# A change to a kernel

A Trainium2 kernel in raw Bass. Each change is traced through the code before it is run; then its result is given, and at the end why.

## The inputs

From the reference program:

~~~python
D_MODEL = 1024
BATCH = 1
SEQ = 256
DEPTH = 2
M_HEADS = 4
M_HEAD_DIM = 128
M_WIDTH = M_HEADS * M_HEAD_DIM
M_CONV = 4
M_CHUNK = 128
M_INIT = -1e30
ROPE_DIM = 64
ROPE_THETA = 10000.0
S_HEADS = 8
S_HEAD_DIM = ROPE_DIM
S_WIDTH = S_HEADS * S_HEAD_DIM
S_KV_RANK = 256
IDX_HEADS = 4
IDX_DIM = ROPE_DIM
IDX_TOPK_MAX = 256
S_QBLOCK = 64
DA_HEADS = 4
DA_HEAD_DIM = ROPE_DIM
DA_V_DIM = 2 * DA_HEAD_DIM
DA_WIDTH = DA_HEADS * DA_V_DIM
DA_QBLOCK = 128
N_BRANCH = 3
BRANCH_WIDTH = 512
FF_DIM = ((8 * D_MODEL + 3 * 256 - 1) // (3 * 256)) * 256
EPS = 1e-6
_SEG_SIZES = (
    2 * M_WIDTH,
    M_WIDTH,
    M_WIDTH,
    2 * M_HEADS,
    S_WIDTH,
    S_KV_RANK,
    IDX_HEADS * IDX_DIM,
    IDX_DIM,
    IDX_HEADS,
    2 * DA_HEADS * DA_HEAD_DIM,
    2 * DA_HEADS * DA_HEAD_DIM,
    DA_WIDTH,
    N_BRANCH * D_MODEL,
)
IN_COLS = sum(_SEG_SIZES)
RET_HEADS = 4
RET_QK_DIM = D_MODEL // RET_HEADS
RET_V_DIM = 2 * RET_QK_DIM
RET_V_TOTAL = RET_HEADS * RET_V_DIM
def setup_inputs(seed=0):
    out = dict(first_inputs(seed))
    for name, value in second_inputs(seed + 1).items():
        if name != "x":
            out[name + "_2"] = value
    return out
def setup_inputs(seed=0):
    import zlib
    import numpy as np
    out = dict(_drawn_inputs(seed))
    spreads = {}
    factors = {'b_gate': 2.691,
     'dsa_kv_norm_g': 3.349,
     'dsa_q_norm_g': 3.19,
     'dsa_k_norm_g': 8.0,
     'norm_ffn0_2': 3.4,
     'norm_final_2': 22.844,
     'norm_mix0_2': 4.488,
     'norm_mix1_2': 8.0,
     'norm_ffn1_2': 64.0}
    for name, (base, spread) in spreads.items():
        noise = np.random.default_rng([zlib.crc32(name.encode()), seed]).standard_normal(out[name].shape)
        drawn = base * np.exp(spread * noise) if base else spread * noise
        out[name] = __import__('jax').numpy.asarray(drawn.astype(out[name].dtype))
    for name, factor in factors.items():
        out[name] = (out[name] * factor).astype(out[name].dtype)
    return out
~~~

## The kernel

This version passes the check below. Parts that the changes do not touch are left out, as marked.

~~~python
import math
from contextlib import ExitStack
import numpy as np
import concourse.bass as bass
from concourse import mybir
F32 = mybir.dt.float32
F32R = mybir.dt.float32r
I32 = mybir.dt.int32
ALU = mybir.AluOpType
ACT = mybir.ActivationFunctionType
AX = mybir.AxisListType
P = 128
D = 1024
KT = D // P
SEQ = 256
TT = SEQ // P
DEPTH = 2
HALF = 512
# ... lines 19 to 27 left out
C_QK, C_V, C_O, C_IF = 0, 1024, 1536, 2048
C_SQ, C_CKV, C_IQ, C_IK, C_IW, C_DQ, C_DK, C_DV, C_G = 2056, 2568, 2824, 3080, 3144, 3148, 3660, 4172, 4684
IN_COLS = 7756
# ... lines 31 to 34 left out
UNIT = 2048
RING = 6
# ... lines 37 to 43 stand in the diff
GROUPS = D_FF // HALF
EXPERT_SPLIT = NE * 6 * GROUPS
ZF = TT * (IN_COLS - C_O)
ZW = IN_COLS - C_O
# ... lines 48 to 63 left out
        self.name, self.sem = name, sem
        self.marked, self.seen = 0, {}
    def tick(self, n=1):
        self.marked += n
        return n
class Engine:
    def __init__(self, eng, name, points):
        self.eng, self.name = eng, name
        self.points, self.at_point = points, {}
    def next(self, sig, n=1):
        sig.seen[self.name] = sig.seen.get(self.name, 0) + n
        return sig.seen[self.name]
# ... lines 76 to 80 left out
def build(nc, a, out):
    ctx = ExitStack()
    with ctx:
        def sb(name, shape, dt=F32):
            return ctx.enter_context(nc.sbuf_tensor(name, shape, dt))
        def signal(name):
            return Signal(name, ctx.enter_context(nc.semaphore(name)))
# ... lines 88 to 95 left out
        with ExitStack() as room:
            ring_low = room.enter_context(nc.sbuf_tensor("ring_low", [P, RING, UNIT], F32R))
        ring = sb("ring", [P, RING, UNIT])
# ... lines 99 to 101 left out
        with ExitStack() as room:
            ybuf_tmp_high = room.enter_context(nc.sbuf_tensor("ybuf_tmp_high", [P, 3 * 4 * SEQ + 4 * HALF], F32R))
# ... lines 104 to 113 left out
        hsum = sb("hsum", [P, 4, 80])
        kA, kB, kY = 0, 50, 66
# ... lines 116 to 130 left out
        with ExitStack() as room:
            oT_high = room.enter_context(nc.sbuf_tensor("oT_high", [P, 2 * KT, SEQ], F32R))
            xs_low = oT_high[:, 0:KT, :]
            xnT_low = oT_high[:, KT:2 * KT, :]
        xs = sb("xs", [P, TT, D])
        xnT = sb("xnT", [P, KT, SEQ])
        kv = xs
        with ExitStack() as mixers:
            def mx(name, shape):
                return mixers.enter_context(nc.sbuf_tensor(name, shape, F32))
# ... lines 141 to 153 left out
        with ExitStack() as ffns:
            def fx(name, shape, dt=F32R):
                return ffns.enter_context(nc.sbuf_tensor(name, shape, dt))
# ... lines 157 to 164 left out
        def overlay(name, skip, shape, dt=F32):
            with ExitStack() as room:
                if skip:
                    room.enter_context(nc.sbuf_tensor(name + "_skip", [P, skip // 4], F32))
                return room.enter_context(nc.sbuf_tensor(name, shape, dt))
        K = 1024
        xparts = overlay("xparts", 0, [P, 2, KT, SEQ], F32R)
        merged_parts = [overlay("merged_high", 4 * K, [P, KT, SEQ], F32R), overlay("merged_low", 16 * K, [P, KT, SEQ], F32R)]
        halves = overlay("halves", 24 * K, [P, HALVES, 2, UNIT // 2], F32R)
        rw = overlay("ret_weights", 16 * K, [P, RH, 384])
        rg = overlay("ret_gate", 56 * K, [P, RH, TT, HALF])
        oT_low = overlay("oT_low", 56 * K, [P, 2 * KT, SEQ], F32R)
        rv = overlay("ret_v", 72 * K, [P, TT, 4 * HALF])
        yparts = overlay("yparts", 56 * K, [P, 2, KT, SEQ], F32R)
        cC = overlay("conv_c", 72 * K, [P, KT, SEQ])
        cu = overlay("conv_u", 80 * K, [P, KT, SEQ])
        at_tile = 4 * ZW
# ... lines 182 to 194 stand in the diff
        def zc(tt, col, n):
            return zt[:, tt, col - C_O:col - C_O + n]
# ... lines 197 to 199 left out
        rk = xnT
# ... lines 201 to 203 left out
        ysb = xnT[:, :, :].rearrange("p (s k) t -> p s (k t)", s=2)
# ... lines 205 to 207 left out
        loaded = [signal(f"weights_loaded{i}") for i in range(RING)]
# ... lines 209 to 216 left out
        for_act = signal("bank_for_act")
        for_dve = signal("bank_for_dve")
        act_freed = signal("act_emptied")
# ... lines 220 to 222 left out
        half_low = signal("half_unit_low")
        low_made = signal("weights_low")
# ... lines 225 to 230 stand in the diff
        dve_step = signal("dve_step")
        setup_dve = signal("setup_by_dve")
# ... lines 233 to 263 left out
        out_dve = signal("output_ready")
        low_banks, unit_of_split = [], []
# ... lines 266 to 271 stand in the diff
            return w[r * 256:(r + 1) * 256, :].rearrange("(k p) c -> p k c", p=P)
        def place(n, shape):
            k, c = shape
            return ring[:, n % RING, 0:k * c].rearrange("p (k c) -> p k c", k=k)
        def place_split(m, shape):
            k, c = shape
            return [split[:, split_place(m), i, 0:k * c].rearrange("p (k c) -> p k c", k=k) for i in range(2)]
        def half_of(n, j, by_column):
            if by_column:
                return place(n, (KT, 256))[:, :, j * P:(j + 1) * P]
            return ring[:, n % RING, j * (UNIT // 2):(j + 1) * (UNIT // 2)]
        def half_place(h):
            return (h if h < LAYER_HALVES + RET_HALVES else h + 2) % HALVES
        def place_half(h, by_column):
            if h < LAYER_HALVES:
                whole = [late_halves[h % HALVES][:, i * (UNIT // 2):(i + 1) * (UNIT // 2)] for i in range(2)]
# ... lines 288 to 298 stand in the diff
        z_v, z_o = (C_V, 512), (C_O, 512)
        z_if_sq, z_ckv, z_index, z_dq, z_dk, z_dv = [(C_IF + 440 * i, min(440, C_G - C_IF - 440 * i)) for i in range(6)]
# ... lines 301 to 314 left out
        def _(eng):
# ... lines 316 to 325 left out
            place_free = {}
            def take(shape):
                n = issued[0]
                issued[0] += 1
                eng.wait_ge(loaded[n % RING].sem, 16 * (n // RING + 1))
                return place(n, shape)
            def take_split(shape):
                issued[0] += 1
                n_split[0] += 1
                unit_of_split.append(issued[0] - 1)
                unit_read.append((low_made, n_split[0]))
                eng.wait_ge(low_made.sem, n_split[0])
                return place_split(n_split[0] - 1, shape)
# ... lines 339 to 341 left out
            def take_half(j, by_column):
# ... lines 343 to 346 left out
                unit_of_half.append((issued[0] - 1, j, by_column))
                if len(half_free) <= h:
                    half_free.append(half_read[h - HALVES])
                if j == 1:
                    unit_read.append((half_low, h + 1))
                eng.wait_ge(half_low.sem, h + 1)
                return place_half(h, by_column)
# ... lines 354 to 367 stand in the diff
                half_read.append((sig or used, (sig or used).marked))
            def free_bank(b):
                for sig, token in last.pop(b, []):
                    eng.wait_ge(sig.sem, token)
            def fill(pool):
                i = turn.get(pool, 0)
# ... lines 374 to 377 left out
            def hand(ins, b, who):
                sig, banks = (for_act, act_banks) if who == "act" else (for_dve, dve_banks)
                ins.then_inc(sig.sem, sig.tick())
                banks.append(b)
                last[b] = [(act_freed if who == "act" else dve_freed, sig.marked)]
# ... lines 383 to 385 left out
            def mm(o, l, r, first, final, **kw):
                return nc.tensor.matmul(o, l, r, start=first, stop=final, **kw)
# ... lines 388 to 401 left out
            def mm3(o, l, r, first, final):
                mm(o, l(0), r(0), first, False)
                mm(o, l(0), r(1), False, False)
                return mm(o, l(1), r(0), False, final)
# ... lines 406 to 507 left out
            def xnT_wait():
                point("xnT")
                eng.wait_ge(act_freed.sem, pe.point("xnT", act_freed))
                eng.wait_ge(dve_freed.sem, pe.point("xnT", dve_freed))
            def xn_tile(k, tt):
                return xnT[:, k, tt * P:(tt + 1) * P]
            def chunk_tiles(n, bias=None):
                views = [take((4, n)), take((4, n))]
                for tt in range(TT):
                    b = fill(ALL)
                    if bias is not None:
                        mm(bank[b][:, 0:n], bias_row[:, bias:bias + 1].broadcast_to([P, P]), bias_parts[:, 0:n], True, False)
                    for k in range(KT):
                        ins = mm(bank[b][:, 0:n], xn_tile(k, tt), views[k // 4][:, k % 4, :],
                                 k == 0 and bias is None, k == KT - 1)
                    hand(ins, b, "act")
                    if tt == TT - 1:
                        read_by(for_act, 2)
                    yield
            def chunk(n):
                for _ in chunk_tiles(n):
# ... lines 529 to 531 left out
            def gate_part(i, k):
                return xnT_low[:, k, :] if i else gate_in_high[:, k, :]
            def split_chunk(n, part, bias=None):
                b = [fill(ALL) for _ in range(TT)]
                for u in range(2):
                    if bias is not None and u == 0:
                        for tt in range(TT):
                            mm(bank[b[tt]][:, 0:n], bias_row[:, bias:bias + 1].broadcast_to([P, P]), bias_parts[:, 0:n],
                               True, False)
                    w = take_column((4, n))
                    ins = []
# ... lines 543 to 549 stand in the diff
                        columns_done(used, 1)
                    else:
                        hand(ins[3], b[0], "act")
                        hand(ins[7], b[1], "act")
                        columns_done(for_act, 1)
                    yield
            def split_feature_major(who):
                w = [take_column((4, 512)) for _ in range(2)]
                for fp in range(2):
                    b = fill(ALL)
# ... lines 560 to 566 stand in the diff
            def feature_major(who, tiles=4):
                views = [take((4, 512)), take((4, 512))]
                for fp in range(2):
                    b = fill(ALL)
                    for f in range(2):
                        for k in range(KT):
                            c = (2 * fp + f) * P
                            ins = mm(bank[b][:, f * SEQ:(f + 1) * SEQ], views[k // 4][:, k % 4, c:c + P],
                                     xnT[:, k, :], k == 0, k == KT - 1)
                    hand(ins, b, who)
                read_by(for_act if who == "act" else for_dve, 2)
            def tiles(body, big):
                if big is None:
# ... lines 580 to 584 left out
            def gate_or_up(n, who, big=None, between=None):
                b = [fill(LOW), fill(LOW)]
                shape = (4, 512) if n == 512 else (8, 256)
# ... lines 588 to 670 left out
            def layer(li):
# ... lines 672 to 677 left out
                def columns(z_chunk, name=None, split=False):
                    if split:
                        for _ in split_chunk(z_chunk[1], mix_part):
# ... lines 681 to 683 left out
                    if name:
                        point(name)
# ... lines 686 to 692 stand in the diff
                        pass
                columns(z_ckv, "ckv", True)
# ... lines 695 to 700 left out
                w = take((2, 1024))
# ... lines 702 to 708 left out
                read_by(for_act, 1)
# ... lines 710 to 748 left out
                def turn_branch():
# ... lines 750 to 752 left out
                    point("branch")
# ... lines 754 to 756 left out
                def branch(br):
                    eng.wait_ge(act_freed.sem, pe.point("branch", act_freed))
                    views = [take((2, 1024)), take((2, 1024))]
                    for h in range(2):
                        for tt in range(TT):
# ... lines 762 to 764 left out
                            for k in range(4):
                                ins = mm(bank[b][:, :], yT[:, br, k, tt * P:(tt + 1) * P],
                                         views[k // 2][:, k % 2, h * HALF:(h + 1) * HALF], k == 0, k == 3)
                            hand(ins, b, "dve")
                    read_by(for_dve, 2)
                columns(z_o, "o")
                turn_heads(lambda tt, c: zc(tt, C_SQ + c, P), lambda tt, c: kv[:, tt, c:c + P])
                columns(z_dq, "dq")
# ... lines 773 to 791 stand in the diff
                    eng.wait_ge(act_freed.sem, pe.point("pT", act_freed))
                    for i, h in enumerate(hs):
# ... lines 794 to 799 left out
                point("dsa")
                mlstm_weights()
# ... lines 802 to 815 stand in the diff
                steps = [(0, 0), (1, 0), (1, 1)]
                def turn_diff(tt, jj):
# ... lines 818 to 821 left out
                next(between)
                next(between, None)
                half_free.append((for_act, for_act.marked))
# ... lines 825 to 994 left out
            def combine(big, ends=False):
# ... lines 996 to 1002 left out
                with eng.If(big):
                    for out in outs:
                        product(1, out, first=True, final=False)
                        product(0, out, first=False, final=True).then_inc(for_dve.sem, 1)
# ... lines 1007 to 1014 left out
            eng.wait_ge(x_low.sem, x_low.marked)
            for e in range(NE):
# ... lines 1017 to 1039 left out
                if e + 1 < NE:
                    eng.wait_ge(x_low.sem, x_low.marked)
            combine(big_before, True)
        @block.scalar
        def _(eng):
# ... lines 1045 to 1047 left out
            def A(out, in_, func, **kw):
                return nc.scalar.activation(out, in_, func, **kw)
            def take():
                eng.wait_ge(for_act.sem, act.next(for_act))
                nth[0] += 1
                return bank[act_banks[nth[0] - 1]]
# ... lines 1054 to 1057 left out
            def roots(o, i):
                eng.wait_ge(mean_sq.sem, act.next(mean_sq))
                A(o, i, ACT.Sqrt).then_inc(root.sem, root.tick())
# ... lines 1061 to 1091 left out
            def half_highs(count):
                for _ in range(count):
# ... lines 1094 to 1096 left out
                    eng.wait_ge(loaded[n % RING].sem, 16 * (n // RING + 1))
                    sig, value = half_free[h]
                    eng.wait_ge(sig.sem, value)
                    A(place_half(h, by_column)[0], half_of(n, j, by_column),
                      ACT.Copy).then_inc(half_high.sem, half_high.tick())
            nth_column = [0]
            def column_highs(count):
                for _ in range(count):
                    c = nth_column[0]
                    nth_column[0] += 1
                    n, size = unit_of_column[c]
# ... lines 1108 to 1115 stand in the diff
            def norm(gain, evacuate=None, order=BY_TILE):
                norm_root(order)
                eng.wait_ge(rstd_dve.sem, act.next(rstd_dve))
                A(xs[:, 1, :], x[:, 1, :], ACT.Copy, scale=xsum[:, 3, 1:2]).then_inc(xs_act.sem, xs_act.tick())
                if evacuate is None:
                    evac_features(gain, xnT, (0, 2))
# ... lines 1122 to 1124 left out
            def expert_high(units, first=dense_splits):
                for _ in range(units):
                    n, m = unit_of_split[nth_split[0]], nth_split[0]
                    nth_split[0] += 1
                    eng.wait_ge(loaded[n % RING].sem, 16 * (n // RING + 1))
                    if m - SPLITS >= first:
                        sig, value = split_read[m - SPLITS]
                        eng.wait_ge(sig.sem, value)
                    A(split[:, split_place(m), 0, :], ring[:, n % RING, :],
                      ACT.Copy).then_inc(high_act.sem, high_act.tick())
# ... lines 1135 to 1139 left out
            def hidden_high(n, late):
                for tt in (1, 0):
                    copy(hidden(0, late)[:, 0:n // P, tt * P:(tt + 1) * P],
                         view=lambda b: b[:, 0:n].rearrange("p (f t) -> p f t", t=P))
# ... lines 1144 to 1166 left out
            def experts_act():
                for e in range(NE):
# ... lines 1169 to 1181 left out
                    bs = [take() for _ in range(4)]
                    for i, b in enumerate(bs):
                        h = i % 2
                        A(ysb[:, 1 - i // 2, h * HALF:(h + 1) * HALF], b[:, :],
                          ACT.Copy).then_inc(act_freed.sem, act_freed.tick())
            def layer(li):
                norm(G_MIX + 8 * li, order=BY_TILE[2:] + BY_TILE[:2] if li else BY_TILE)
                eng.wait_ge(act_freed.sem, act.point("xnT", act_freed))
                eng.wait_ge(dve_freed.sem, act.point("xnT", dve_freed))
                for i in range(2):
                    A(mix_high[i][:, :, :], xnT[:, 4 * i:4 * i + 4, :], ACT.Copy).then_inc(mix_high_made.sem, mix_high_made.tick())
                column_highs(2)
                for c in range(4):
                    copy(cpad[:, 2 * c:2 * c + 2, 3:SEQ + 3], view=lambda b: b[:, :].rearrange("p (f t) -> p f t", f=2))
                    if c in (1, 3):
                        column_highs(2)
                def z_evac(col, n, func=ACT.Copy):
# ... lines 1199 to 1208 stand in the diff
                def turned_heads(first):
                    for w in (first, first + 1):
                        for half in range(2):
                            copy(hT4[:, w, 2 * half:2 * half + 2, :].rearrange("p f t -> p (f t)"))
# ... lines 1213 to 1219 stand in the diff
                            h += 8 * tt
                            s = pbuf[:, j, i * ns:(i + 1) * ns]
                            ins = A(s, s, ACT.Exp, bias=nmax[:, h:h + 1], accum_out=psum_row[:, 0, h:h + 1])
                        ins.then_inc(prob_act.sem, prob_act.tick())
                z_evac(*z_ckv)
                column_highs(2)
                for f in range(KT):
                    eng.wait_ge(conv_dve.sem, act.next(conv_dve))
                    A(mqkT[:, f, :], mqkT[:, f, :], ACT.Silu).then_inc(silu_act.sem, silu_act.tick())
# ... lines 1229 to 1231 left out
                z_evac(*z_index)
                z_evac(*z_if_sq)
# ... lines 1234 to 1241 left out
                A(f, f, ACT.Exp, scale=-1.0).then_inc(act_step.sem, act_step.tick())
                eng.wait_ge(act_step.sem, act.latest(act_step))
                A(f, f, ACT.Ln, bias=1.0).then_inc(logf_act.sem, logf_act.tick())
                roots(hsum[:, 2, kB:kY], hsum[:, 1, kB:kY])
                for tt in range(TT):
                    copy(v_ext[:, tt, :, 0:M_DH], view=lambda b: b[:, :].rearrange("p (h d) -> p h d", h=4))
                z_evac(*z_o, ACT.Sigmoid)
# ... lines 1249 to 1267 stand in the diff
                    eng.wait_ge(dve_freed.sem, act.point("exponents", dve_freed))
                    for s, c in enumerate((slice(0, SEQ), slice(SEQ, 384))):
# ... lines 1270 to 1283 stand in the diff
                        A(zc(tt, C_G + (4 + i) * HALF, HALF), b[:, :],
                          ACT.Sigmoid).then_inc(act_freed.sem, act_freed.tick())
# ... lines 1286 to 1290 left out
                roots(hsum[:, 2, kY:kY + 8], hsum[:, 1, kY:kY + 8])
                for half in range(2):
                    b = take()
                    ins = A(yT[:, 2, 2 * half:2 * half + 2, :].rearrange("p f t -> p (f t)"), b[:, :], ACT.Copy,
# ... lines 1295 to 1306 left out
            def setup():
# ... lines 1308 to 1313 left out
                A(lam[:, 1, :], lam[:, 0, :], ACT.Exp).then_inc(lam_act.sem, lam_act.tick())
# ... lines 1315 to 1326 left out
            def o_highs():
                for _ in range(2):
# ... lines 1329 to 1331 left out
                    A(oT_high[:, 2 * fp:2 * fp + 2, :].rearrange("p f t -> p (f t)"), b[:, :],
                      ACT.Copy).then_inc(act_freed.sem, act_freed.tick())
# ... lines 1334 to 1351 left out
            first = layer_splits * DEPTH
# ... lines 1353 to 1364 left out
            for c in range(4):
                half_highs(2)
                eng.wait_ge(dve_freed.sem, act.point("conv2 B", dve_freed))
                A(yparts[:, 0, 2 * c:2 * c + 2, :], cC[:, 2 * c:2 * c + 2, :],
                  ACT.Copy).then_inc(y_high.sem, y_high.tick())
# ... lines 1370 to 1380 left out
            A(rt2[:, 3, :], rt2[:, 2, :], ACT.Exp).then_inc(exp2_act.sem, exp2_act.tick())
# ... lines 1382 to 1386 left out
        def _(eng):
# ... lines 1388 to 1390 left out
            def take():
                eng.wait_ge(for_dve.sem, dve.next(for_dve))
                nth[0] += 1
                return bank[dve_banks[nth[0] - 1]]
# ... lines 1395 to 1443 left out
            def weights_low(units):
                for _ in range(units):
# ... lines 1446 to 1448 left out
                    V.tensor_tensor(split[:, split_place(m), 1, :], ring[:, n % RING, :],
                                    split[:, split_place(m), 0, :].bitcast(F32),
                                    ALU.subtract).then_inc(low_made.sem, low_made.tick())
            nth_half = [0]
            def half_lows(count):
                for _ in range(count):
# ... lines 1455 to 1457 left out
                    high, low = place_half(h, by_column)
                    eng.wait_ge(half_high.sem, h + 1)
                    V.tensor_tensor(low, half_of(n, j, by_column), high.bitcast(F32),
                                    ALU.subtract).then_inc(half_low.sem, half_low.tick())
# ... lines 1462 to 1465 left out
            def turned_low(kp):
# ... lines 1467 to 1469 left out
                high, low = (merged_parts[i][:, 2 * kp:2 * kp + 2, :].rearrange("p f t -> p (f t)") for i in range(2))
                V.tensor_tensor(low, b[:, :], high.bitcast(F32), ALU.subtract).then_inc(x_low.sem, 1)
# ... lines 1472 to 1493 left out
            def hidden_lows(n, late):
                eng.wait_ge(act_freed.sem, dve.point("turned", act_freed))
                for tt in (1, 0):
                    b = bank[low_banks[nth_low[0]]]
                    nth_low[0] += 1
                    high, low = (hidden(i, late)[:, 0:n // P, tt * P:(tt + 1) * P] for i in range(2))
                    V.tensor_tensor(low, b[:, 0:n].rearrange("p (f t) -> p f t", t=P), high.bitcast(F32),
                                    ALU.subtract).then_inc(hidden_low.sem, 1)
# ... lines 1502 to 1513 left out
            def experts_dve():
                for e in range(NE):
                    for i in range(GROUPS):
# ... lines 1517 to 1524 left out
                        if i == 0 and e + 1 < NE:
                            eng.wait_ge(for_act.sem, dve.point("put", act_freed))
# ... lines 1527 to 1557 left out
            def setup():
# ... lines 1559 to 1573 left out
                low = bias_parts[32:32 + DEPTH * 6, :]
                V.tensor_tensor(low, bstage[32:32 + DEPTH * 6, :], low.bitcast(F32),
                                ALU.subtract).then_inc(bias_made.sem, bias_made.tick())
# ... lines 1577 to 1593 left out
            def mlstm_scans():
# ... lines 1595 to 1597 left out
                then(V.scalar_tensor_tensor(f, f, 0.0, rowf[:, ROW_LOG, :], ALU.min, ALU.subtract))
                then(V.tensor_tensor_scan(total, one, f, 0.0, ALU.mult, ALU.add))
                then(V.tensor_tensor(key, i, total, ALU.subtract))
                then(V.tensor_tensor_scan(cm, one, key, NEG, ALU.mult, ALU.max))
                then(V.scalar_tensor_tensor(rowf[:, ROW_FLOOR, :], total, -1.0, cm, ALU.mult, ALU.subtract))
# ... lines 1603 to 1605 left out
            def column_lows(count):
                for _ in range(count):
                    c = nth_column[0]
# ... lines 1609 to 1617 stand in the diff
                    V.tensor_tensor(xs_low[:, 4 * i:4 * i + 4, :], xnT[:, 4 * i:4 * i + 4, :], mix_high[i][:, :, :].bitcast(F32),
                                    ALU.subtract)
            def convolve(li):
                for f in range(KT):
                    if f == 4:
                        column_lows(2)
                    if f == 6:
                        column_lows(2)
# ... lines 1626 to 1645 left out
            def mlstm_weights():
# ... lines 1647 to 1649 left out
                for h in range(M_HEADS):
# ... lines 1651 to 1654 left out
                    b = take()
# ... lines 1656 to 1659 left out
            def mlstm_values():
                eng.wait_ge(floor_act.sem, dve.next(floor_act))
                for h in range(M_HEADS):
                    b = take()
# ... lines 1664 to 1670 left out
                    then(V.reciprocal(r, d))
                    for tt in range(TT):
# ... lines 1673 to 1678 stand in the diff
                    ins = V.tensor_tensor(yb[:, tt, :], yb[:, tt, :], zc(tt, C_O, HALF), ALU.mult)
                ins.then_inc(yb_dve.sem, yb_dve.tick())
            def top_keys():
                for tt in range(TT):
                    n, o = (P, 0) if tt == 0 else (SEQ, P)
                    acc = idx[:, o:o + n]
                    for n_th, h in enumerate((0, 2, 1, 3)):
                        if h < 2:
                            b = take()
# ... lines 1688 to 1721 left out
            def layer(li):
# ... lines 1723 to 1727 left out
                column_lows(2)
                convolve(li)
                def z_heads(r, lo, hi):
                    return hsum[:, r, kA:kB].rearrange("p (t c) -> p t c", t=TT)[:, :, lo:hi]
                def z_sums(cols):
                    for tt in range(TT):
                        o = kA + 25 * tt
                        for i, (col, nh, w) in cols:
                            heads_sum(heads(zc(tt, col, nh * w), nh), nh, w, hsum[:, 0, o + 8 * i:o + 8 * i + nh])
# ... lines 1737 to 1739 left out
                def rope_from_z(col, i):
                    for tt in range(TT):
                        c = kA + 25 * tt + 8 * i
                        rope(zc(tt, col, 512), 8, tt, hsum[:, 3, c:c + 8], qk_gain[:, (0, 2, 3)[i], li, :],
                             done=rope_dve if tt else None)
# ... lines 1745 to 1756 stand in the diff
                for k in range(2):
                    g = G_KV + 2 * li + k
# ... lines 1759 to 1761 left out
                for tt in range(TT):
                    rope(zc(tt, C_IQ, 256), 4, tt, None, None)
                    both = tmp[:, 3, tt * P:(tt + 1) * P]
                    then(V.tensor_scalar(iw[:, tt, :], zc(tt, C_IW, IDX_HEADS), (IDX_HEADS * HD) ** -0.5, None, ALU.mult))
                    rope(zc(tt, C_IK, HD), 1, tt, None, None, dst=heads(both[:, 0:HD], 1))
# ... lines 1767 to 1772 left out
                rope_from_z(C_SQ, 0)
                mlstm_rows(li)
                eng.wait_ge(act_freed.sem, dve.point("kv", act_freed))
                for tt in range(TT):
                    heads_sum(heads(kv[:, tt, 0:HALF], 8), 8, HD, hsum[:, 0, kB + 8 * tt:kB + 8 * tt + 8])
                mean_squares(hsum[:, 1, kB:kY], hsum[:, 0, kB:kY], HD)
                then(inverse_root(hsum, slice(kB, kY)))
                for tt in range(TT):
                    rope(kv[:, tt, 0:HALF], 8, tt, hsum[:, 3, kB + 8 * tt:kB + 8 * tt + 8], qk_gain[:, 1, li, :],
# ... lines 1782 to 1785 left out
                eng.wait_ge(act_freed.sem, dve.point("dq", act_freed))
                z_sums(((1, (C_DQ, 8, HD)),))
# ... lines 1788 to 1803 stand in the diff
                        for tt in range(TT):
                            if br == 2 and (h, tt) == (1, 1):
                                turned_low(0)
                                turned_low(1)
                            b = take()
                            g = zc(tt, C_G + br * D + h * HALF, HALF)
                            m = xs[:, tt, h * HALF:(h + 1) * HALF]
                            if first:
                                emptied(V.tensor_tensor(m, b[:, :], g, ALU.mult))
                            else:
# ... lines 1814 to 1816 left out
                                if br == 0:
                                    then(ins)
# ... lines 1819 to 1831 stand in the diff
                then(V.reciprocal(psum_row[:, 1, :], psum_row[:, 0, :]))
                then(V.tensor_scalar(psum_row[:, 2, :], psum_row[:, 1, :], lam[:, 3, li:li + 1], None, ALU.mult))
                for n in range(8):
# ... lines 1835 to 1840 left out
                    then(V.tensor_scalar(t, pbuf[:, j + 1, cols], psum_row[:, 2, c + 1:c + 2], None, ALU.mult))
                    p = pbuf[:, j, cols]
# ... lines 1843 to 1850 stand in the diff
                eng.wait_ge(dve_freed.sem, dve.latest(dve_freed))
                out_norm().then_inc(yb_dve.sem, yb_dve.tick())
# ... lines 1853 to 1909 left out
            def o_lows(h):
                for fp in (2 * h, 2 * h + 1):
# ... lines 1912 to 1915 left out
                    V.tensor_tensor(oT_low[:, f, :].rearrange("p f t -> p (f t)"), b[:, :],
                                    oT_high[:, f, :].rearrange("p f t -> p (f t)").bitcast(F32),
                                    ALU.subtract).then_inc(x_low.sem, 1)
# ... lines 1919 to 1947 left out
            for c in range(4):
# ... lines 1949 to 1955 left out
                V.tensor_tensor(yparts[:, 1, pair, :], cC[:, pair, :], yparts[:, 0, pair, :].bitcast(F32),
                                ALU.subtract).then_inc(y_low.sem, y_low.tick())
# ... lines 1958 to 2016 left out
        def _(eng):
# ... lines 2018 to 2034 left out
            def stream(src, shape):
# ... lines 2036 to 2039 left out
                eng.dma_start(place(n, shape), src).then_inc(loaded[n % RING].sem, 16)
# ... lines 2041 to 2050 left out
            def ffn_stream(groups, wg, wu, wd):
                def part(w, c, width):
                    if width == 512:
                        columns(w, c)
                    else:
                        stream(w[:, c:c + width].rearrange("(k p) c -> p k c", p=P), (8, width))
                for i in range(len(groups) + 1):
                    if i < len(groups):
                        c, width = groups[i]
                        part(wg, c, width)
                        part(wu, c, width)
                    if i:
                        c, width = groups[i - 1]
                        rows_of(wd, width // 256, c // 256)
            for li in range(DEPTH):
                w_in = a["w_in"][li]
                def gates(branch):
                    for i in range(2):
                        columns(w_in, C_G + (2 * branch + i) * HALF)
                def branch(br):
# ... lines 2071 to 2106 left out
def tables():
# ... lines 2108 to 2114 left out
    for tt in range(TT):
# ... lines 2116 to 2121 left out
    row, col = np.arange(P)[:, None], np.arange(P)[None, :]
# ... lines 2123 to 2160 left out
~~~

## The check

Each version is built for the chip and then run in the instruction-level simulator with its race detector on. The run must end, and the outputs must be finite and agree with the reference within bounds. A version can fail by a data race, a semaphore race, a deadlock, NaN or inf, wrong values, a read of memory that it has not written, or a refusal by the build. The simulator fills memory that was never written with NaN and refuses most reads of bytes that still belong to an earlier tile. The race detector takes semaphore waits and drains, with what follows from them, as order. Queue order serves between TensorE's matmuls and transposes, except in the row-tile case below; on another engine it does not order a compute instruction's write after an earlier compute instruction's read, whatever the distance. It also counts as data races, when nothing orders them, two engines on one PSUM bank and 32-partition quadrant, reads included; two matmuls from different row tiles of one tiling mode into one bank and quadrant; and two Pool instructions in which different Q7 cores both read or both write the same 16 partitions, the cores being counted from each operand's start partition. A wait on an engine's compute instruction covers its earlier compute instructions. Most reads of SBUF or PSUM bytes last written under another tensor's name are refused, padding included.

## Change 1, to the kernel above

~~~diff
--- before.py
+++ after.py
@@ -37,7 +37,7 @@
 SPLITS = 4
 HALVES = 4
 LAYER_HALVES = DEPTH * KT
-LAYER_COLUMNS = 16
+LAYER_COLUMNS = 20
 RET_HALVES = 8 * 2 + 8 * 4 + 2 * KT
 EARLY = 4
 PARAMS = 6
@@ -182,13 +182,25 @@
         at_gates = 4 * (C_G - C_O)
         at_heads = 4 * (ZF + TT * M_HEADS * (M_DH + 1))
         at_pbuf = at_heads + 4 * (CP + KT * SEQ)
-        columns_high = [overlay("columns_high0", at_gates, [P, UNIT], F32R),
-                        overlay("columns_high1", at_tile + at_gates, [P, UNIT], F32R),
-                        overlay("columns_high2", at_pbuf + 4 * 3 * HALF, [P, UNIT], F32R), ybuf_tmp_high[:, 0:UNIT]]
+        z_high = overlay("z_high", 0, [P, TT, ZW], F32R)
         mix_high = [overlay(f"mix_high{i}", i * at_tile + at_gates + 4 * UNIT, [P, KT // 2, SEQ], F32R) for i in range(TT)]
-        gates_high = [overlay("gates_high0", 4 * (C_IF - C_O), [P, UNIT], F32R),
-                      overlay("gates_high1", at_tile + 4 * (C_IF - C_O), [P, UNIT], F32R),
-                      overlay("gates_high2", at_heads + 4 * UNIT, [P, UNIT], F32R)]
+        def in_tile(tt, col):
+            return z_high[:, tt, col - C_O:col - C_O + UNIT], {(tt, col, 0), (tt, col, 1)}
+        def in_tiles(col):
+            c = col - C_O
+            return z_high[:, :, c:c + UNIT // 2], {(tt, at, i) for tt in range(TT) for at, i in
+                                                   {C_G: ((C_G, 0),), C_IF: ((C_IF, 0),)}.get(col, ((col, 0),))}
+        def outside(name, at, view=None):
+            return (overlay(name, at, [P, UNIT], F32R)[:, :] if view is None else view), {name}
+        probs_room = outside("columns_high2", at_pbuf + 4 * 3 * HALF)
+        rows_room = outside("rows", 0, ybuf_tmp_high[:, 0:UNIT])
+        heads_room = outside("gates_high2", at_heads + 4 * UNIT)
+        first, second = [in_tile(tt, C_G) for tt in range(TT)]
+        dead, also_dead = [in_tile(tt, C_IF) for tt in range(TT)]
+        both_dead, branch0, branch2 = in_tiles(C_IF), in_tiles(C_G), in_tiles(C_G + 2 * D)
+        homes = [first, second, probs_room, rows_room, first, second, probs_room, rows_room,
+                 both_dead, branch0, branch2, both_dead,
+                 dead, also_dead, branch2, dead, also_dead, branch2, heads_room, dead]
         gate_in_high = overlay("gate_in_high", at_heads, [P, KT, SEQ], F32R)
         bank = [ctx.enter_context(nc.psum_tensor(f"bank{i}", [P, HALF], F32)) for i in range(8)]
         zt = z[:, :].rearrange("p (t c) -> p t c", t=TT)
@@ -225,6 +237,7 @@
         column_high = signal("column_unit_high")
         column_low = signal("column_unit_low")
         mix_high_made = signal("mixer_inputs_high")
+        gate_low = signal("gate_inputs_low")
         x_low = signal("inputs_low")
         hidden_low = signal("hidden_low")
         act_step = signal("act_step")
@@ -266,6 +279,7 @@
         act_banks, dve_banks, points, unit_read, split_read = [], [], {}, [], []
         unit_of_half, half_read, half_free = [], [], []
         unit_of_column, column_read, column_free = [], [], []
+        input_read = []
         def unit_k(w, col, n, kh):
             return w[kh * HALF:(kh + 1) * HALF, col:col + n].rearrange("(k p) c -> p k c", p=P)
         def unit_r(w, r):
@@ -288,11 +302,19 @@
             else:
                 whole = [halves[:, half_place(h), i, :] for i in range(2)]
             return [w.rearrange("p (k c) -> p k c", k=KT) for w in whole] if by_column else whole
-        def column_place(c):
-            i = c % LAYER_COLUMNS
-            if i < 8:
-                return columns_high[i % 4]
-            return gates_high[2 if i == 14 else 0 if i == 15 else i % 2]
+        def column_place(c, size=UNIT):
+            n = unit_of_column[c][0] % RING
+            high = homes[c % LAYER_COLUMNS][0]
+            flat = len(high.shape) == 2
+            views = [ring[:, n, 0:size], ring_low[:, n, 0:size]]
+            if flat:
+                return high[:, 0:size], *views
+            return high, *[v.rearrange("p (t c) -> p t c", t=TT) for v in views]
+        def column_tiles(c, width):
+            high, _, low = column_place(c)
+            if len(high.shape) == 2:
+                return [lambda k, v=v: v[:, k * width:(k + 1) * width] for v in (high, low)]
+            return [lambda k, v=v: v[:, k // 2, k % 2 * width:(k % 2 + 1) * width] for v in (high, low)]
         def group_units(i, groups):
             up = (2 if groups[i][1] == HALF else 1) if i < len(groups) else 0
             return up, groups[i - 1][1] // 256 if i else 0
@@ -354,14 +376,13 @@
             def take_column(shape):
                 n, c = issued[0], len(unit_of_column)
                 issued[0] += 1
-                i = c % LAYER_COLUMNS
-                before = {14: [], 15: [c - 3]}.get(i, [c - 4] if 4 <= i < 8 else [c - 2] if i > 9 else [])
-                column_free.append([column_read[j] for j in before] + place_free.pop(i, []))
                 k, width = shape
                 unit_of_column.append((n, k * width))
+                i = c % LAYER_COLUMNS
+                before = [j for j in range(i) if homes[j][1] & homes[i][1]][-2:]
+                column_free.append([column_read[c - i + j] for j in before] + place_free.pop(i, []))
                 eng.wait_ge(column_low.sem, c + 1)
-                whole = (column_place(c)[:, 0:k * width], ring_low[:, n % RING, 0:k * width])
-                return [v.rearrange("p (k c) -> p k c", k=k) for v in whole]
+                return column_tiles(c, width)
             def half_done(ins=None, sig=None):
                 if ins is not None:
                     ins.then_inc(used.sem, used.tick())
@@ -543,7 +564,7 @@
                     for tt in range(TT):
                         c = slice(tt * P, (tt + 1) * P)
                         for k in range(4 * u, 4 * u + 4):
-                            ins.append(mm3(bank[b[tt]][:, 0:n], lambda i: part(i, k)[:, c], lambda i: w[i][:, k % 4, :],
+                            ins.append(mm3(bank[b[tt]][:, 0:n], lambda i: part(i, k)[:, c], lambda i: w[i](k % 4),
                                            k == 0 and bias is None, k == KT - 1))
                     if u == 0:
                         ins[-1].then_inc(used.sem, used.tick())
@@ -560,7 +581,7 @@
                     for f in range(2):
                         for k in range(KT):
                             c = (2 * fp + f) * P
-                            ins = mm3(bank[b][:, f * SEQ:(f + 1) * SEQ], lambda i: w[k // 4][i][:, k % 4, c:c + P],
+                            ins = mm3(bank[b][:, f * SEQ:(f + 1) * SEQ], lambda i: w[k // 4][i](k % 4)[:, c:c + P],
                                       lambda i: mix_part(i, k), k == 0, k == KT - 1)
                     hand(ins, b, who)
                 columns_done(for_act, 2)
@@ -686,7 +707,7 @@
                 def gate_tiles(branch):
                     for i in range(2):
                         b = 6 * li + 2 * branch + i
-                        yield from (chunk_tiles(512, bias=b) if branch == 1 else split_chunk(512, gate_part, bias=b))
+                        yield from split_chunk(512, gate_part, bias=b)
                     point("gates")
                 def gates(branch):
                     for _ in gate_tiles(branch):
@@ -773,19 +794,23 @@
                 head_scores(0)
                 columns(z_dk, "dk")
                 columns(z_dv, "dv")
+                input_read.append(for_act.marked)
                 def turn_probs(j):
                     eng.wait_ge(prob_act.sem, 12 * li + j + 1)
                     transposes(lambda i: pbuf[:, j, i * P:(i + 1) * P], 4, "act")
                     point("pT")
                 eng.wait_ge(bias_made.sem, 1)
                 between = gate_tiles(1)
-                next(between)
                 turn_probs(0)
                 for j in range(6):
                     tt, _, hs = score_bank(j)
                     if j < 5:
                         turn_probs(j + 1)
-                    if j < 4:
+                    if j == 1:
+                        eng.wait_ge(gate_low.sem, pe.next(gate_low))
+                    if 0 < j < 5:
+                        next(between)
+                    if j == 4:
                         next(between, None)
                     if j in (0, 2):
                         bo = fill(ALL)
@@ -802,14 +827,14 @@
                 eng.wait_ge(dve_freed.sem, pe.point("dsa", dve_freed))
                 turn_branch()
                 turn_heads(lambda tt, c: zc(tt, C_DQ + c, P), lambda tt, c: zc(tt, C_DK + c, P))
-                place_free[8] = place_free[9] = [(for_act, for_act.marked)]
+                place_free[12] = place_free[13] = [(for_act, for_act.marked)]
                 branch(1)
                 mlstm_values()
                 gates(0)
                 eng.wait_ge(yb_dve.sem, pe.next(yb_dve))
                 turn_branch()
                 head_scores(2)
-                place_free[14] = [(for_dve, for_dve.marked)]
+                place_free[18] = [(for_dve, for_dve.marked)]
                 between = gate_tiles(2)
                 for _ in range(3):
                     next(between)
@@ -1108,8 +1133,8 @@
                     eng.wait_ge(loaded[n % RING].sem, 16 * (n // RING + 1))
                     for sig, value in column_free[c]:
                         eng.wait_ge(sig.sem, value)
-                    A(column_place(c)[:, 0:size], ring[:, n % RING, 0:size],
-                      ACT.Copy).then_inc(column_high.sem, column_high.tick())
+                    high, whole, _ = column_place(c, size)
+                    A(high, whole, ACT.Copy).then_inc(column_high.sem, column_high.tick())
             def input_highs(gain):
                 half_highs(2)
                 highs(gain, xparts)
@@ -1199,10 +1224,6 @@
                     for tt in range(TT):
                         b = take()
                         A(zc(tt, col, n), b[:, 0:n], func).then_inc(act_freed.sem, act_freed.tick())
-                def gates(branch):
-                    for i in range(2):
-                        column_highs(2)
-                        z_evac(C_G + (2 * branch + i) * HALF, HALF, ACT.Sigmoid)
                 def head_roots(lo, hi):
                     o, i = (hsum[:, r, kA:kB].rearrange("p (t c) -> p t c", t=TT)[:, :, lo:hi] for r in (2, 1))
                     roots(o, i)
@@ -1213,7 +1234,7 @@
                 def exps(highs_at=None):
                     for j in range(6):
                         if j == highs_at:
-                            column_highs(1)
+                            column_highs(2)
                         tt, ns, hs = score_bank(j)
                         eng.wait_ge(score_dve.sem, act.next(score_dve))
                         for i, h in enumerate(hs):
@@ -1249,19 +1270,19 @@
                 turned_heads(0)
                 z_evac(*z_dq)
                 exps()
+                A(gate_in_high[:, :, :], xnT[:, :, :], ACT.Copy).then_inc(mix_high_made.sem, mix_high_made.tick())
+                column_highs(1)
                 z_evac(*z_dk)
+                column_highs(1)
                 head_roots(8, 24)
+                column_highs(1)
                 z_evac(*z_dv)
-                tile = iter([(0, 0), (1, 0), (0, 1), (1, 1)])
-                def gate_tile():
-                    tt, i = next(tile)
-                    b = take()
-                    A(zc(tt, C_G + (2 + i) * HALF, HALF), b[:, :], ACT.Sigmoid).then_inc(act_freed.sem, act_freed.tick())
-                gate_tile()
                 for j in range(6):
                     copy(pT[:, j % 2, :])
-                    if 0 < j < 4:
-                        gate_tile()
+                    if j == 2:
+                        column_highs(1)
+                    if j in (3, 5):
+                        z_evac(C_G + (2 + j // 5) * HALF, HALF, ACT.Sigmoid)
                 eng.wait_ge(dve_freed.sem, act.point("floor", dve_freed))
                 A(floor[:, 1, :], floor[:, 0, :], ACT.Exp).then_inc(floor_act.sem, floor_act.tick())
                 for h in range(M_HEADS):
@@ -1270,14 +1291,14 @@
                         ins = A(pbuf[:, h, c], pbuf[:, h, c], ACT.Exp, bias=floor[:, 4, 4 * s + h:4 * s + h + 1])
                     ins.then_inc(decay_act.sem, decay_act.tick())
                 evac_features(None, yT[:, 1, :, :], (0, 1))
-                A(gate_in_high[:, :, :], xnT[:, :, :], ACT.Copy).then_inc(mix_high_made.sem, mix_high_made.tick())
                 turned_heads(2)
+                column_highs(4)
+                z_evac(C_G, HALF, ACT.Sigmoid)
+                roots(hsum[:, 2, kY:kY + 8], hsum[:, 1, kY:kY + 8])
                 column_highs(2)
-                roots(hsum[:, 2, kY:kY + 8], hsum[:, 1, kY:kY + 8])
-                gates(0)
+                z_evac(C_G + HALF, HALF, ACT.Sigmoid)
                 evac_features(G_MN + 4 * li, yT[:, 0, :, :], (0, 1))
-                exps(highs_at=3)
-                column_highs(1)
+                exps(highs_at=1)
                 def last_gates(tts, i):
                     for tt in tts:
                         b = take()
@@ -1609,9 +1630,8 @@
                     nth_column[0] += 1
                     n, size = unit_of_column[c]
                     eng.wait_ge(column_high.sem, c + 1)
-                    V.tensor_tensor(ring_low[:, n % RING, 0:size], ring[:, n % RING, 0:size],
-                                    column_place(c)[:, 0:size].bitcast(F32),
-                                    ALU.subtract).then_inc(column_low.sem, column_low.tick())
+                    high, whole, low = column_place(c, size)
+                    V.tensor_tensor(low, whole, high.bitcast(F32), ALU.subtract).then_inc(column_low.sem, column_low.tick())
             def mix_lows():
                 for i in range(2):
                     eng.wait_ge(mix_high_made.sem, dve.next(mix_high_made))
@@ -1673,6 +1693,7 @@
                         ins = V.tensor_scalar(yb[:, tt, h * P:(h + 1) * P], nd[:, tt, 0:128], r[:, tt:tt + 1], None,
                                               ALU.mult)
                     emptied(ins)
+                column_lows(1)
                 then(out_norm())
                 eng.wait_ge(act_freed.sem, dve.point("o", act_freed))
                 for tt in range(TT):
@@ -1745,12 +1766,12 @@
                 eng.wait_ge(act_freed.sem, dve.point("ckv", act_freed))
                 z_sums(((3, (C_CKV, 1, 256)),))
                 mean_squares(z_heads(1, 24, 25), z_heads(0, 24, 25), KV_RANK)
+                column_lows(2)
                 z_inverse(24, 25)
                 for tt in range(TT):
                     c = kA + 25 * tt + 24
                     ins = V.tensor_scalar(yb[:, tt, 0:256], zc(tt, C_CKV, 256), hsum[:, 3, c:c + 1], None, ALU.mult)
                 ins.then_inc(kvn_dve.sem, kvn_dve.tick())
-                column_lows(2)
                 if li == 0:
                     setup()
                 b = take()
@@ -1788,16 +1809,25 @@
                 eng.wait_ge(act_freed.sem, dve.point("dk", act_freed))
                 z_sums(((2, (C_DK, 8, HD)),))
                 mean_squares(z_heads(1, 8, 24), z_heads(0, 8, 24), HD)
+                column_lows(1)
                 z_inverse(8, 24)
+                column_lows(2)
+                eng.wait_ge(mix_high_made.sem, dve.next(mix_high_made))
+                eng.wait_ge(for_act.sem, input_read[li])
+                V.tensor_tensor(xnT_low, xnT[:, :, :], gate_in_high[:, :, :].bitcast(F32),
+                                ALU.subtract).then_inc(gate_low.sem, gate_low.tick())
                 rope_from_z(C_DQ, 1)
-                rope_from_z(C_DK, 2)
                 eng.wait_ge(prob_act.sem, 12 * li + 6)
                 then(V.reciprocal(psum_row[:, 1, :], psum_row[:, 0, :]))
-                for tt in range(TT):
+                def attended(tt):
                     b = take()
                     ins = V.tensor_tensor(heads(yb[:, tt, :], 8), heads(b[:, :], 8), bc(psum_row[:, 1, 8 * tt:8 * tt + 8], HD),
                                           ALU.mult)
                     ins.then_inc(dve_freed.sem, dve_freed.tick())
+                column_lows(1)
+                attended(0)
+                rope_from_z(C_DK, 2)
+                attended(1)
                 def merge(br, first):
                     eng.wait_ge(act_freed.sem, dve.point("gates", act_freed))
                     for h in range(2):
@@ -1819,13 +1849,11 @@
                                 elif tt == TT - 1:
                                     ins.then_inc(mrg_dve.sem, mrg_dve.tick())
                 mlstm_weights()
-                eng.wait_ge(mix_high_made.sem, dve.next(mix_high_made))
-                V.tensor_tensor(xnT_low, xnT[:, :, :], gate_in_high[:, :, :].bitcast(F32), ALU.subtract)
                 column_lows(1)
                 merge(1, True)
-                column_lows(1)
+                column_lows(2)
                 mlstm_values()
-                column_lows(3)
+                column_lows(2)
                 scores(lambda tt: const[:, K_DIAG:K_DIAG + P] if tt == 0 else causal2)
                 column_lows(2)
                 eng.wait_ge(prob_act.sem, 12 * li + 12)
@@ -1843,8 +1871,6 @@
                     ins = V.scalar_tensor_tensor(p, p, psum_row[:, 1, c:c + 1], t, ALU.mult, ALU.add)
                     if n in (3, 5, 7):
                         ins.then_inc(diff_dve.sem, diff_dve.tick())
-                    if n == 3:
-                        column_lows(1)
                 for tt in range(TT):
                     b = take()
                     V.tensor_copy(yb[:, tt, :], b[:, :]).then_inc(dve_freed.sem, dve_freed.tick())
~~~

### Trace

1. The hunks in order:
   - `LAYER_COLUMNS` goes from 16 to 20.
   - `columns_high` and `gates_high` give way to `z_high` (F32R over z, offset 0) and a 20-entry `homes` list with area tags.
   - New semaphore `gate_low`; new list `input_read`.
   - `column_place` returns (high, whole, low); `column_tiles` gives per-k views.
   - `take_column` derives its frees from the tags.
   - `split_chunk` and `split_feature_major` index `w[i](k % 4)`.
   - Branch 1 gates become split; PE takes them at j = 1 to 4 of the attention loop.
   - `place_free` keys become 12, 13 and 18.
   - ACT: the `gate_in_high` copy and the `column_highs` calls move; the gate evacuations move.
   - DVE: the `column_lows` calls, the `xnT_low` subtraction and `attended` move.

2. Geometry. `ZW` = 7756 - 1536 = 6220. `C_G - C_O` = 3148 and 3148 + 3072 = 6220, so the gate area ends each tile exactly. `in_tile(tt, C_G)` covers C_G to C_G+2047 of one tile. `branch0` covers C_G to C_G+1023 of both tiles. `branch2` covers C_G+2048 to C_G+3071 of both, exactly the `mix_high` areas (`at_gates + 4 * UNIT`, 1024 floats each). `dead` covers 2048 to 4095, clear of DV at 4172. `both_dead` covers 2048 to 3071, clear of IK (3080) and IW (3144). Bounds hold.

3. Counts. Mixer columns are 0 to 7, branch 1 takes 8 to 11, branch 0 takes 12 to 15, branch 2 takes 16 to 19. ACT highs after the mixers: 1+1+1, then 1 at j = 2, then 4, 2, and 2 in `exps(highs_at=1)`, which makes 12. DVE lows: 1, 2, 1, 1, 2, 1 (inside `mlstm_values`), 2, 2, also 12. They agree.

4. Frees from the tags:
   - Column 9 (`branch0`) matches 0, 1, 4, 5 and keeps 4 and 5.
   - 11 matches 8.
   - 12 and 13 keep 8 and 11, plus `place_free`.
   - 14 matches 10.
   - 15 keeps 11 and 12; 16 keeps 11 and 13.
   - 17 keeps 10 and 14.
   - 19 keeps 12 and 15.
   - 8 and 10 get none.

   For 8, ACT has already passed `turned_heads(0)` and `exps()`; SQ was turned by PE before that. For 10, the last mixer matmuls were handed to ACT and evacuated before. `column_read` entries exist at each lookup because PE calls `columns_done` per column. This closes for homes against homes.

5. Is `xnT_low` safe so early? `xnT_low` lies in `oT_high`, at the bytes of `xnT`, so the subtraction is in place. PE still needs fp32 `xnT` for DK and DV. DVE waits `for_act.sem, input_read[li]`, recorded after `columns(z_dv, "dv")`, and waits `mix_high_made` for the ACT copy. PE waits `gate_low` before column 8. The gate chunk no longer reads `xnT`. Closed.

6. Does `gate_in_high`, now copied right after `exps()`, overwrite heads still being scored? `exps()` waits for all six `score_dve` steps, which follow the PE scores of `head_scores(0)`. What else lies at `at_heads` is declared in left-out lines; nothing printed contradicts the copy.

7. Deadlock in the attention loop? PE hands ACT: pT0, pT1, pT2, pT3, two gate banks (j = 2), pT4, pT5, two gate banks (j = 4). ACT takes copies 0 to 3, `z_evac` (two), 4, 5, `z_evac` (two). The orders match. Column 11's high, before pT3's copy, waits for column 8's `used` mark, issued at j = 1 after `gate_low`. DVE reaches `gate_low` after lows 8 to 10, whose highs ACT issues before DV's evacuation; column 10's high needs a ring slot six units back, DK's first, already read. `attended(0)` waits only for column 11's low. No cycle shows.

8. `column_highs(4)` covers 12 to 15 before any branch 0 evacuation. Column 15 waits for PE's read of 12, whose low DVE makes after `mlstm_weights()`. PE reaches it after `mlstm_values()`, with no ACT evacuation of branch 0 needed between. Column 13's low needs only 13's high; 14's waits on 10. Closed.

9. The homes also lie in the gates' own output columns. Does an evacuation overwrite a home still being read?
   - Branch 1 writes C_G+1024 to C_G+2047; its columns 8 to 11 are in 2048–3071, `branch0` and `branch2`. No overlap.
   - Branch 0 writes C_G to C_G+1023; its columns 12 to 15 are in `dead`, `also_dead` and `branch2`. No overlap. Column 9 finished earlier.
   - Branch 2 writes C_G+2048 to C_G+3071. Column 17, the second unit of its first half, has home `branch2`: the same columns, in both tiles.

10. Column 17 by hand. In `split_chunk` with u = 1, `ins[0..3]` are tt = 0, k = 4 to 7, and `ins[4..7]` are tt = 1, k = 4 to 7. Every one reads `w[i](k % 4)`. For k = 4 the high view is `v[:, 0, 0:512]`, which is `z_high[:, 0, ...]` at C_G+2048 to C_G+2559. The hands are `hand(ins[3], b[0], "act")` and `hand(ins[7], b[1], "act")`.

    ACT's `last_gates` does `b = take()`, which waits for one more `for_act`, then writes `A(zc(tt, C_G + (4 + i) * HALF, HALF), b[:, :], ACT.Sigmoid)`. For tt = 0, i = 0 this is C_G+2048 to C_G+2559 of tile 0: exactly the bytes that `ins[4]` reads. The first bank taken is the tile 0 bank, whose token is posted by `ins[3]`, before `ins[4]`.

11. Does any other wait order `ins[7]` before that write? Before it, ACT runs `exps(highs_at=1)`: column 18 waits `place_free[18]` (`for_dve` at `head_scores(2)`), column 19 waits reads 12 and 15, and `score_dve` comes from DVE, whose preceding `column_lows(2)` are inputs to columns 16 and 17 and do not await PE's reads of them. `columns_done(for_act, 1)` for column 17 would be the right token, but no later home asks for it. The calls of `last_gates` lie in left-out lines; a wait on another semaphore there cannot be excluded. Takes come in hand order, so no `take` of a later bank can precede tile 0.

    Before the change this unit sat in `gates_high`, at C_IF or the heads, so that early handoff was harmless. PE and ACT are independent engines; the Trainium skill says unsynchronised concurrent access to the same memory is a real hazard.

12. Operand legality: ring views `p (t c)` with t = 2 match `z_high[:, :, c:c+1024]`, all units in such homes being 4×512 = 2048. Copies and subtractions have equal shapes, in SBUF. DVE writes the low part in place over `ring` as before. Nothing is refused on the printed lines.

13. Weighing: the counts, frees and hand orders close. The one fault is the ACT sigmoid write of tile 0, first half of branch 2, against PE's tile 1 matmuls still reading column 17's high part. No printed wait orders them, so the forecast is a data race, with some doubt left by the omitted lines around the `last_gates` calls.

Verdict before the run: it fails with a data race (chance of passing: 27 in 100).

### Result

The version failed with a data race.

~~~text
RaceCondition: Single-core race (core 0)
WRITE(z) without proper synchronization with prior op READ(z_high) which is PE instruction #813, but this WRITE is only synchronized with PE instructions through #810.
Prior Instruction I-1024 :  PE Matmult out=[dt.float32@bank7_set:[[512, 128], [1, 512]]] in=[dt.float32r@z_high_set+5196:[[12440, 128], [1, 512]], dt.float32r@oT_high_set+3200:[[4096, 128], [1, 128]]] start_tensor_calc=False stop_tensor_calc=False tile_size=(128, 128) tile_position=(0, 0) 
Current Instruction I-19835 : ACT Activation wait:S[bank_for_act]>=55 out=[dt.float32@z_set+5196:[[12440, 128], [1, 512]]] in=[dt.float32@bank6_set:[[512, 128], [1, 512]], 0, 1, 0] func=ActivationFunctionType.Sigmoid  update:S[act_emptied]++1
~~~

## Trying a fix

Step 10 found it: ACT `I-19835` (`bank_for_act` >= 55, `bank6`) writes `z` at +5196; PE #813 (`I-1024`, `bank7`), part of `ins[4]`, reads `z_high` there. Order reaches #810, `ins[3]`. `last_gates` must await column 17's read; only tile 0's early handoff needs it.

~~~diff
--- before.py
+++ after.py
@@ -1301,4 +1301,6 @@
                 exps(highs_at=1)
                 def last_gates(tts, i):
+                    sig, value = column_read[LAYER_COLUMNS * li + 17]
+                    eng.wait_ge(sig.sem, value)
                     for tt in tts:
                         b = take()
~~~

Column 17's entry, made after `hand(ins[7], b[1], "act")`, orders all its matmuls before the sigmoid. PE fills both banks before either group and nothing blocks it between the hands, so no cycle arises. Later calls repeat a wait already met. The remaining risk is that `columns_done` is left out, though its entries are used as signal and value pairs, and that layer 1 or the later phases hide a second fault. Chance of passing: 82 in 100.

The patched version passed the check.

The pass confirms that waiting for column 17's entry in `column_read` orders the sigmoid after the reads and adds no deadlock; the patched version was not run on a chip. It cures the fault and keeps all homes. It gives up ACT's tile 0 sigmoid beside tile 1's last matmuls. Handing that bank later in `split_chunk` would also serve, but it would change the handoff of every chunk computed there. What `columns_done` records stands in left-out lines; the pass agrees with the reading the patch relies on.

## Why change 1 failed

The deciding rule is the check's: of its engine's own instructions, a token on a compute instruction orders only that one and the earlier compute ones, so later matmuls stay unordered. Before the change the second unit of this half lay in `gates_high`, at `C_IF` of tile 1, which these sigmoids do not write. The Trainium skill's architecture page says the engines run in parallel and unsynced access to one memory is a real hazard, so a chip could overwrite weights still being read (not run).

The trace in hindsight. The forecast was right, and step 10 decided it; step 11 found no other printed wait. One line of step 7 is too strong: `attended(0)` also waits, in its `take()`, for the bank that PE hands to DVE; the forecast did not rest on it. The counts hold: 1+1+1+1+4+2+2 = 12 highs, 1+2+1+1+2+1+2+2 = 12 lows. The doubt about the `last_gates` calls in left-out lines is settled by the run: no wait there orders this write far enough. Step 6 rested partly on left-out declarations at `at_heads`. The pass of the patched version supports steps 5 to 8 in the simulator only. No second fault showed.

To carry over. When weights are parked in the bytes a later result will fill, check that the write of that result is ordered after the last matmul that reads the bytes it overwrites: by the token that releases the result, or by another wait, as in the patch. A token posted after one tile's matmuls does not cover the next tile's.
